# A change to a kernel

A Trainium2 kernel in Tile. Each change is traced through the code before it is run; then its result is given, and at the end why.

## The reference

~~~python
import numpy as np
def setup_inputs():
    B, C, H, W = 8, 64, 256, 256
    return {"x": np.random.randn(B, C, H, W).astype(np.float32)}
def reference(x):
    B, C, H, W = x.shape
    pH, pW = 8, 8
    oH, oW = H // pH, W // pW
    x_r = x.reshape(B, C, oH, pH, oW, pW)
    pooled = x_r.max(axis=(3, 5))
    upsampled = np.repeat(np.repeat(pooled, pH, axis=2), pW, axis=3)
    return (x - upsampled).astype(np.float32)
import numpy as _np_drawn
_drawn = setup_inputs
def setup_inputs():
    _np_drawn.random.seed(95305849)
    return _drawn()
~~~

## The kernel

This version passes the check below.

~~~python
from contextlib import ExitStack
import concourse.bass as bass
import concourse.tile as tile
from concourse import bass_utils, mybir
from concourse._compat import with_exitstack
F32 = mybir.dt.float32
ROW = 2048
HEAD, HEAD_OUT = [2, 2], [2, 2]
SIZE, TILES = 5, 24
TAIL = [2, 1, 1]
SLOTS = 5
@with_exitstack
def kernel_body(
    ctx: ExitStack,
    tc: tile.TileContext,
    x: bass.AP,
    out: bass.AP,
):
    nc = tc.nc
    P = nc.NUM_PARTITIONS
    B, C, H, W = x.shape
    pH = pW = 8
    oW = W // pW
    x_rows = x.rearrange("b c (oh ph) w -> (b c oh) (ph w)", ph=pH)
    out_rows = out.rearrange("b c (oh ph) w -> (b c oh) (ph w)", ph=pH)
    sizes = [sum(HEAD)] + [SIZE] * TILES + [sum(TAIL)]
    assert sum(sizes) * P == x_rows.shape[0] and max(sizes) == SIZE
    starts = [P * sum(sizes[:i]) for i in range(len(sizes))]
    last = len(sizes) - 1
    data = ctx.enter_context(tc.tile_pool(name="data", bufs=1))
    ring = data.tile([P, SLOTS * SIZE * ROW], F32, name="ring")
    tops = data.tile([P, SLOTS * SIZE * oW], F32, name="tops")
    first = [tc.alloc_semaphore(f"first{i}") for i in range(len(HEAD))]
    loaded = [tc.alloc_semaphore(f"loaded{i}") for i in range(SLOTS)]
    stored = [tc.alloc_semaphore(f"stored{i}") for i in range(SLOTS)]
    final = tc.alloc_semaphore("final")
    filled = tc.alloc_semaphore("filled")
    reduced = tc.alloc_semaphore("reduced")
    pooled = tc.alloc_semaphore("pooled")
    ready = tc.alloc_semaphore("ready")
    def slot_of(i):
        return (i - 1) % SLOTS
    def dram(rows, i):
        n = sizes[i]
        return rows[starts[i] : starts[i] + P * n].rearrange("(p r) d -> p (r d)", r=n)
    def sbuf(i, lo, R):
        at = (slot_of(i) * SIZE + lo) * ROW
        return ring[:, at : at + R * ROW]
    def top(i, lo, R):
        at = (slot_of(i) * SIZE + lo) * oW
        return tops[:, at : at + R * oW]
    def cuts(parts):
        lo = 0
        for R in parts:
            yield lo, R
            lo += R
    def take(sem, n):
        nc.vector.wait_ge(sem, n).then_inc(sem, -n)
    def pool_and_subtract(part, top, R, nth=None):
        wins = part.rearrange("p (r ph ow pw) -> p r ph ow pw", r=R, ph=pH, ow=oW)
        maxs = top.rearrange("p (r ow) -> p r ow", r=R)
        nc.vector.tensor_reduce(
            out=maxs if R > 1 else maxs[:, 0],
            in_=(
                wins.rearrange("p r ph ow pw -> p r ow ph pw")
                if R > 1
                else wins[:, 0].rearrange("p ph ow pw -> p ow ph pw")
            ),
            axis=mybir.AxisListType.XY,
            op=mybir.AluOpType.max,
        ).then_inc(reduced if nth is None else pooled, 1)
        if nth is None:
            take(reduced, 1)
        else:
            nc.vector.wait_ge(pooled, nth)
        for r in range(R):
            sub = nc.vector.tensor_tensor(
                out=wins[:, r],
                in0=wins[:, r],
                in1=maxs[:, r].unsqueeze(1).unsqueeze(3).to_broadcast([P, pH, oW, pW]),
                op=mybir.AluOpType.subtract,
            )
        sub.then_inc(ready, 1)
    with tc.tile_critical(no_gpsimd_drain=True):
        landed = [0] * SLOTS
        for i in range(len(sizes)):
            slot = slot_of(i)
            if landed[slot]:
                nc.sync.wait_ge(stored[slot], 16 * landed[slot])
            for k, (lo, R) in enumerate(cuts(HEAD if i == 0 else [sizes[i]])):
                part = slice(lo * ROW, (lo + R) * ROW)
                nc.sync.dma_start(out=sbuf(i, lo, R), in_=dram(x_rows, i)[:, part]).then_inc(
                    first[k] if i == 0 else loaded[slot], 16
                )
            landed[slot] += len(HEAD_OUT) if i == 0 else 1
        for i in range(1, last):
            turn = (i - 1) // SLOTS + 1
            nc.tensor.wait_ge(loaded[slot_of(i)], 16 * turn).then_inc(filled, 1)
        done = n_final = 0
        for i in range(len(sizes)):
            for lo, R in cuts(HEAD_OUT if i == 0 else TAIL if i == last else [SIZE]):
                part = slice(lo * ROW, (lo + R) * ROW)
                done = [sum(HEAD[: k + 1]) for k in range(len(HEAD))].index(lo + R) + 1 if i == 0 else done + 1
                nc.scalar.wait_ge(ready, done)
                nc.scalar.dma_start(out=dram(out_rows, i)[:, part], in_=sbuf(i, lo, R)).then_inc(
                    stored[slot_of(i)] if i + SLOTS <= last else final, 16
                )
                n_final += i + SLOTS > last
        nc.scalar.wait_ge(final, 16 * n_final)
        for k, (lo, R) in enumerate(cuts(HEAD)):
            nc.vector.wait_ge(first[k], 16)
            pool_and_subtract(sbuf(0, lo, R), top(0, lo, R), R, k + 1)
        with nc.vector.Fori(0, TILES) as i:
            slot = i % SLOTS
            take(filled, 1)
            pool_and_subtract(
                ring[:, bass.ds(slot * (SIZE * ROW), SIZE * ROW)],
                tops[:, bass.ds(slot * (SIZE * oW), SIZE * oW)],
                SIZE,
            )
        nc.vector.wait_ge(loaded[slot_of(last)], 16 * ((last - 1) // SLOTS + 1))
        for k, (lo, R) in enumerate(cuts(TAIL)):
            pool_and_subtract(sbuf(last, lo, R), top(last, lo, R), R, len(HEAD) + k + 1)
_INS = ['x']
_OUTS = [((8, 64, 256, 256), 'float32')]
def kernel(**inputs):
    import numpy as _np
    import concourse.bacc as _bacc
    import concourse.tile as _tile
    from concourse import mybir as _mybir
    from concourse.bass_utils import run_bass_kernel_spmd as _run
    nc = _bacc.Bacc("TRN2", target_bir_lowering=False, num_devices=1)
    arrays, args = {}, []
    for name in _INS:
        a = _np.ascontiguousarray(inputs[name])
        if a.dtype.kind in "iu":
            a = a.astype(_np.int64)
        arrays[f"in_{name}_dram"] = a
        args.append(nc.dram_tensor(f"in_{name}_dram", a.shape, _mybir.dt.from_np(a.dtype), kind="ExternalInput").ap())
    for i, (shape, dtype) in enumerate(_OUTS):
        dt = _mybir.dt.from_np(_np.dtype(dtype))
        args.append(nc.dram_tensor(f"out_{i}_dram", shape, dt, kind="ExternalOutput").ap())
    with _tile.TileContext(nc) as tc:
        kernel_body(tc, *args)
    r = _run(nc, [arrays], core_ids=[0])
    got = tuple(r.results[0][f"out_{i}_dram"] for i in range(len(_OUTS)))
    return got[0]
~~~

## The check

Each version is built for the chip and then run in the instruction-level simulator with its race detector on. The run must end, and the outputs must be finite and agree with the reference within bounds. A version can fail by a data race, a semaphore race, a deadlock, NaN or inf, wrong values, a read of memory that it has not written, or a refusal by the build. The simulator fills memory that was never written with NaN and refuses most reads of bytes that still belong to an earlier tile. Tile gives a tile its slot at its first write; tiles of one tag take their slots in the order in which the code first writes them, while other ready work may be reordered; a deadlock over slots is found when the kernel is built.

## Change 1, to the kernel above

~~~diff
--- before.py
+++ after.py
@@ -27,9 +27,8 @@
     assert sum(sizes) * P == x_rows.shape[0] and max(sizes) == SIZE
     starts = [P * sum(sizes[:i]) for i in range(len(sizes))]
     last = len(sizes) - 1
-    data = ctx.enter_context(tc.tile_pool(name="data", bufs=1))
-    ring = data.tile([P, SLOTS * SIZE * ROW], F32, name="ring")
-    tops = data.tile([P, SLOTS * SIZE * oW], F32, name="tops")
+    ring = nc.alloc_sbuf_tensor("ring", [P, SLOTS * SIZE * ROW], F32).ap()
+    tops = nc.alloc_sbuf_tensor("tops", [P, SLOTS * SIZE * oW], F32).ap()
     first = [tc.alloc_semaphore(f"first{i}") for i in range(len(HEAD))]
     loaded = [tc.alloc_semaphore(f"loaded{i}") for i in range(SLOTS)]
     stored = [tc.alloc_semaphore(f"stored{i}") for i in range(SLOTS)]
@@ -81,7 +80,7 @@
                 op=mybir.AluOpType.subtract,
             )
         sub.then_inc(ready, 1)
-    with tc.tile_critical(no_gpsimd_drain=True):
+    with tc.tile_critical(sync_engine=nc.sync.engine, no_gpsimd_drain=True):
         landed = [0] * SLOTS
         for i in range(len(sizes)):
             slot = slot_of(i)
@@ -93,9 +92,11 @@
                     first[k] if i == 0 else loaded[slot], 16
                 )
             landed[slot] += len(HEAD_OUT) if i == 0 else 1
+    with tc.tile_critical(sync_engine=nc.tensor.engine, no_gpsimd_drain=True):
         for i in range(1, last):
             turn = (i - 1) // SLOTS + 1
             nc.tensor.wait_ge(loaded[slot_of(i)], 16 * turn).then_inc(filled, 1)
+    with tc.tile_critical(sync_engine=nc.scalar.engine, no_gpsimd_drain=True):
         done = n_final = 0
         for i in range(len(sizes)):
             for lo, R in cuts(HEAD_OUT if i == 0 else TAIL if i == last else [SIZE]):
@@ -107,6 +108,7 @@
                 )
                 n_final += i + SLOTS > last
         nc.scalar.wait_ge(final, 16 * n_final)
+    with tc.tile_critical(sync_engine=nc.vector.engine, no_gpsimd_drain=True):
         for k, (lo, R) in enumerate(cuts(HEAD)):
             nc.vector.wait_ge(first[k], 16)
             pool_and_subtract(sbuf(0, lo, R), top(0, lo, R), R, k + 1)
~~~

### Trace

1. The diff, hunk by hunk.
 - Hunk 1: `ring` and `tops` come from `nc.alloc_sbuf_tensor(...).ap()` instead of the pool `data`. Shapes, dtype and names of use stay.
 - Hunk 2: the first `tile_critical` gains `sync_engine=nc.sync.engine` and now holds only the loads.
 - Hunk 3: the `nc.tensor` waits on `loaded` that increment `filled` get a critical of their own, and the stores with the `final` wait get another, on scalar.
 - Hunk 4: the vector work gets a fourth critical.

2. Space. `ring` takes 5·5·2048·4 = 204800 bytes per partition; `tops` takes 25·32·4 = 3200. The sum is 208000 bytes. The Trainium skill's SBUF page gives 224 KiB active less 16 KiB of DMA scratch, about 208 KiB, so about 4,800 bytes remain. Both sizes are whole multiples of 128, so such padding adds nothing. The pool that held the same bytes is gone, so nothing is held twice.

3. Operands. `.ap()` yields an access pattern, and the uses are `ring[:, at : at + R * ROW]`, `bass.ds(...)` slices, and rearranges of the results. Partition dimension is 128 and the free axis is sliced within 51200 columns. The largest dynamic start is slot 4: 4·10240 = 40960, ending at 51200. In bounds.

4. Does splitting lose an order? Suspicion: the single block ordered engines among themselves. Inside it, the instructions already synchronised only by the printed semaphores. Each semaphore keeps its increments and waits. The loads run on sync, the relays on tensor, the stores on scalar, the arithmetic on vector; each new block holds exactly one engine's stream, so per-engine program order is as before.

5. Do the blocks become serial? If block 2 had to follow block 1's end, block 1 at i = 5 waits `stored[4]` ≥ 32, which only block 3 supplies, after `ready` from block 4. A serial order would hang. Tile derives an order from the access history of its tiles. `ring` and `tops` are now raw tensors, not pool tiles, so they bring no tile history or release. `x` is only read (block 1), and `out` only written (block 3), so DRAM gives no edge. Each block names its own engine as `sync_engine`, and the engines differ. On the printed lines no block has to wait for another. Whether the builder records raw tensors is not printed; no line shows such an edge.

6. Loads by hand. i = 0 goes to slot 4 in two DMAs, on `first[0]` and `first[1]`; `landed[4]` = 2. i = 1..4 fill slots 0..3 without waiting. i = 5, slot 4, waits `stored[4]` ≥ 32, met only by both head stores in full. i = 6 waits `stored[0]` ≥ 16. i = 25, slot 4, has `landed` 2+4 = 6 and waits 96: head 2 plus tiles 5, 10, 15, 20. Each wait needs every store issued so far, so no partial count passes.

7. Relay. For i = 1 the tensor engine waits `loaded[0]` ≥ 16, then adds to `filled`. For i = 24, slot 3, turn 5, it waits 80. The next load into a slot waits on that slot's store, which follows vector work on it, so two loads never share an unfinished count. Vector takes one `filled` per trip. Its trip 0 is slot 0, matching tile 1; trip 12 is slot 2, matching tile 13; trip 23 is slot 3, matching tile 24. The tail waits `loaded[4]` ≥ 80: tiles 5, 10, 15, 20, 25, five loads.

8. Stores. `ready` rises 2 in the head, 24 in the loop, 3 in the tail: 29. Scalar counts `done` 1, 2, then 3..26, then 27..29. The increment is on the last subtract of a part, and vector is FIFO, so earlier rows are done. `final` receives tiles 21..24 and three tail stores: 7·16 = 112, which scalar waits for.

9. First reads. `tops` is written by the reduce before the subtract, with `pooled` at 1 to 5 or `reduced` taken between. `tops` slot reuse is all on vector: the next reduce over a slot comes five parts later, after the earlier subtracts, themselves precursors of the store gate. `ring` bytes are written by a waited load before any read.

10. End. Sync leaves no unwaited loads: vector or tensor waits on all. Early stores are waited by sync, late ones by scalar. The unsplit block's end therefore supplied no needed completion.

11. Weighing. The riskiest matter is block 1 being ordered before block 3; the raw tensors in `ring = nc.alloc_sbuf_tensor(...)` take away the shared tiles that would order them, and `stored`, `ready` and `filled` carry the true dependencies. A hang is the remaining risk; a pass is forecast.

Verdict before the run: it passes the check (chance of passing: 80 in 100).

### Result

The version deadlocked.

~~~text
DeadlockException: Deadlock detected!
simulate(): machine quiescent with 5 timeline(s) still parked — deadlock:
  Core 0: SP waits for ACT, ACT waits for SP.
  The program has branches, so an instruction said to be still to come may never run.
  Core 0: SP is stuck at I-64 (DMACopy, kernel.py:91): stored4 (Sem111) is 0 and must be >= 32. ACT I-134 (DMACopy, kernel.py:106) would add 16, but comes 5 instructions after I-364, where ACT is stuck; 5 more instructions would add to it.
  Core 0: ACT is stuck at I-364 (EventSemaphore): SP_sequencer_49 (Sem117) is 1 and must be >= 3. SP I-231 (Drain, just after kernel.py:91) would add 1, but comes 23 instructions after I-64, where SP is stuck; 1 more instruction would add to it.
  Core 0: DVE is stuck at I-370 (EventSemaphore): PE_sequencer_49 (Sem119) is 0 and must be >= 3. PE I-234 (NoOp) would add 1, but PE is stuck at it; 2 more instructions would add to it.
  Core 0: PL is stuck at I-347 (EventSemaphore, just before kernel.py:145): barrier_Pool_Activation_PE_DVE_SP_gather (Sem96) is 0 and must be >= 4. ACT I-338 (Drain) would add 1, but comes 40 instructions after I-364, where ACT is stuck; 7 more instructions would add to it.
  Core 0: PE is stuck at I-234 (NoOp): SP_sequencer_49 (Sem117) is 1 and must be >= 3. SP I-231 (Drain, just after kernel.py:91) would add 1, but comes 23 instructions after I-64, where SP is stuck; 1 more instruction would add to it.
~~~

## Why change 1 failed

Another version passed the same check. Against the failing version:

~~~diff
--- before.py
+++ after.py
@@ -27,8 +27,9 @@
     assert sum(sizes) * P == x_rows.shape[0] and max(sizes) == SIZE
     starts = [P * sum(sizes[:i]) for i in range(len(sizes))]
     last = len(sizes) - 1
-    ring = nc.alloc_sbuf_tensor("ring", [P, SLOTS * SIZE * ROW], F32).ap()
-    tops = nc.alloc_sbuf_tensor("tops", [P, SLOTS * SIZE * oW], F32).ap()
+    data = ctx.enter_context(tc.tile_pool(name="data", bufs=1))
+    ring = data.tile([P, SLOTS * SIZE * ROW], F32, name="ring")
+    tops = data.tile([P, SLOTS * SIZE * oW], F32, name="tops")
     first = [tc.alloc_semaphore(f"first{i}") for i in range(len(HEAD))]
     loaded = [tc.alloc_semaphore(f"loaded{i}") for i in range(SLOTS)]
     stored = [tc.alloc_semaphore(f"stored{i}") for i in range(SLOTS)]
@@ -80,7 +81,7 @@
                 op=mybir.AluOpType.subtract,
             )
         sub.then_inc(ready, 1)
-    with tc.tile_critical(sync_engine=nc.sync.engine, no_gpsimd_drain=True):
+    with tc.tile_critical(sync_engine=nc.scalar.engine, no_gpsimd_drain=True):
         landed = [0] * SLOTS
         for i in range(len(sizes)):
             slot = slot_of(i)
@@ -92,11 +93,9 @@
                     first[k] if i == 0 else loaded[slot], 16
                 )
             landed[slot] += len(HEAD_OUT) if i == 0 else 1
-    with tc.tile_critical(sync_engine=nc.tensor.engine, no_gpsimd_drain=True):
         for i in range(1, last):
             turn = (i - 1) // SLOTS + 1
             nc.tensor.wait_ge(loaded[slot_of(i)], 16 * turn).then_inc(filled, 1)
-    with tc.tile_critical(sync_engine=nc.scalar.engine, no_gpsimd_drain=True):
         done = n_final = 0
         for i in range(len(sizes)):
             for lo, R in cuts(HEAD_OUT if i == 0 else TAIL if i == last else [SIZE]):
@@ -108,7 +107,6 @@
                 )
                 n_final += i + SLOTS > last
         nc.scalar.wait_ge(final, 16 * n_final)
-    with tc.tile_critical(sync_engine=nc.vector.engine, no_gpsimd_drain=True):
         for k, (lo, R) in enumerate(cuts(HEAD)):
             nc.vector.wait_ge(first[k], 16)
             pool_and_subtract(sbuf(0, lo, R), top(0, lo, R), R, k + 1)
~~~

The change cuts one `tile_critical` into four, each with its own `sync_engine`. The message shows the built program ordering them: ACT at I-364 and PE at I-234 wait for `SP_sequencer_49` to reach 3, which stands at 1. SP's Drain I-231, after its loads, would add one of the two missing increments, and one more instruction would add to it. DVE waits likewise on PE's sequencer.

SP cannot reach that Drain. It issues the two head loads and tiles 1 to 4, then at tile 5 meets `nc.sync.wait_ge(stored[slot], 16 * landed[slot])` with slot 4 and `landed` 2, so 32. Only ACT's stores add to `stored4`, which is still 0, and the first, I-134, lies after I-364. SP waits for ACT and ACT for SP.

The deciding rule, that these later blocks wait for SP's closing Drain, comes from the message. What made Tile draw that edge is not printed.

The passing version removes the three inner `with tc.tile_critical` lines, so all four streams share one block and no section boundary stands between loads and stores: a cure. The single block protected these same lines in the original. It also restores the pool and names `nc.scalar.engine`, which the original did not.

A chip would likely hang too (not run): the waits are in the built program, and the Trainium skill's page on debugging hangs lists unsatisfiable semaphore waits as a cause.

The trace in hindsight. Step 5 went wrong. It computed the right failure, that a serial order hangs at i = 5 on `stored[4]` ≥ 32, and then dismissed it with "On the printed lines no block has to wait for another". It assumed that only tile or DRAM access history could order critical sections and that raw tensors left them free. No printed line established that, and the step itself admitted that the builder's record was unknown.

The code showed the danger: `sync_engine=` was named on each new block, and the semaphores cross block edges both ways, with `stored` going from the third block to the first and `loaded` from the first to the second. Any order at a boundary closes a cycle.

Step 4 counted only the printed semaphores, omitting those that a section boundary adds. Step 11 repeated step 5's assumption. The recounted arithmetic of steps 2 and 6 to 8 holds: 208000 bytes, waits of 32 and 96, 29 `ready` increments, 112 on `final`.

To carry over. When one `tile_critical` whose engines signal each other both ways is split into several, check whether each block could run to its end before the next starts. If an earlier block waits for an increment that only a later block makes, an ordering wait between them deadlocks.
